# A change to a kernel

A Trainium2 kernel in raw Bass. Each change is traced through the code before it is run; then its result is given, and at the end why.

## The inputs

From the reference program:

~~~python
D_MODEL = 1024
BATCH = 1
SEQ = 256
DEPTH = 2
N_A_LAYERS = DEPTH // 2
N_B_LAYERS = DEPTH - N_A_LAYERS
POOL_WINDOWS = (2, 4, 8, 16)
N_POOL_GROUPS = len(POOL_WINDOWS)
POOL_GROUP = D_MODEL // N_POOL_GROUPS
HEAD_DIM = 64
N_HEADS = D_MODEL // HEAD_DIM
MOBA_BLOCK = 256
MOBA_TOPK = 3
Q_BLOCK = 128
NUM_BUCKETS = 32
MAX_DISTANCE = 128
D_FF = -(-8 * D_MODEL // (3 * 256)) * 256
EPS = 1e-6
N_MIXERS = 4
N_HEADS_GROUP = D_MODEL // (N_MIXERS * HEAD_DIM)
GROUP_WIDTH = N_HEADS_GROUP * HEAD_DIM
MIX_WIDTH = N_MIXERS * GROUP_WIDTH
Q_BLK = 128
GRID_W = 64
NA_ROWS = 8
NA_COLS = 16
DIFF_QK_DIM = HEAD_DIM // 2
DIL_PATTERNS = ((128, 1), (512, 4), (2048, 16))
MLA_Q_RANK = D_MODEL // 4
MLA_KV_RANK = D_MODEL // 8
MLA_NOPE = HEAD_DIM
MLA_ROPE = HEAD_DIM // 2
MLA_V = HEAD_DIM
ROPE_THETA = 10000.0
T5_BUCKETS = 32
T5_MAX_DIST = 1024
T5_HEADS = 2 * N_HEADS_GROUP
D_FF_2 = ((8 * D_MODEL + 3 * 256 - 1) // (3 * 256)) * 256
_drawn_inputs = setup_inputs
def setup_inputs(seed=0):
    out = dict(first_inputs(seed))
    for name, value in second_inputs(seed + 1).items():
        if name != "x":
            out[name + "_2"] = value
    return out
def setup_inputs(seed=0):
    import zlib
    import numpy as np
    out = dict(_drawn_inputs(seed))
    spreads = {}
    factors = {'kv_norm': 2.668, 'na_rpb_2': 4.45, 'mla_q_norm_2': 8.0, 'mla_kv_norm_2': 6.864}
    for name, (base, spread) in spreads.items():
        noise = np.random.default_rng([zlib.crc32(name.encode()), seed]).standard_normal(out[name].shape)
        drawn = base * np.exp(spread * noise) if base else spread * noise
        out[name] = __import__('jax').numpy.asarray(drawn.astype(out[name].dtype))
    for name, factor in factors.items():
        out[name] = (out[name] * factor).astype(out[name].dtype)
    return out
~~~

## The kernel

This version passes the check below. Parts that the changes do not touch are left out, as marked.

~~~python
import math
from contextlib import ExitStack
import numpy as np
import concourse.bass as bass
from concourse import mybir
F32 = mybir.dt.float32
F32R = mybir.dt.float32r
ALU = mybir.AluOpType
ACT = mybir.ActivationFunctionType
AX_X = mybir.AxisListType.X
P = 128
T = 256
D = 1024
TT = T // P
KC = D // P
# ... lines 16 to 25 left out
IDLE_MATMULS = (10, 5, 6, 5)
HD = 64
NBUCKET = 32
SEQ_D = 2 * T
MLA_QR, MLA_KVR, ROPE = 256, 128, 32
# ... lines 31 to 34 left out
BAND_W = P + 32
T5_ROW = 64
POOL_U = 0
FFN_U = [1, 50, 99, 148]
# ... lines 39 to 57 left out
def shape_constants():
# ... lines 59 to 86 left out
    first = np.clip(c - 8, 0, 48)[:, None]
    inside = (c[None, :] >= first) & (c[None, :] < first + 16)
    out["c_nmask"] = np.tile(np.where(inside, 0, NEG).astype(f)[:, ::-1], (2, 1))
    half = ROPE // 2
# ... lines 91 to 142 left out
def bass_two_stacks(nc, a, c, out):
    ctx = ExitStack()
    with ctx:
        def sb(name, shape, dt=F32):
            return ctx.enter_context(nc.sbuf_tensor(name, shape, dt))
        def sem(name):
            return ctx.enter_context(nc.semaphore(name))
# ... lines 150 to 152 left out
        x = sb("x", [P, TT, D])
        xn = sb("xn", [P, TT, D])
        gains = sb("gains", [P, 2, D])
        h_both = sb("h_both", [P, KC, 2, T], F32R)
        h_hi, h_lo = h_both[:, :, 0, :], h_both[:, :, 1, :]
# ... lines 158 to 162 left out
        vg = sb("vg", [P, 2, TT, 4 * HD])
# ... lines 164 to 168 left out
        ssq = sb("ssq", [P, TT, 2])
        usq = sb("usq", [P, TT])
# ... lines 171 to 179 left out
        msm = sb("msm", [P, TT, 2])
        tables = sb("tables", [T5_ROW + NBUCKET + 1, 24])
        gcol = sb("gcol", [P, KC])
        nmask = sb("nmask", [P, 64])
        rope = sb("rope", [P, T])
        rope_tok = sb("rope_tok", [P, TT, 2 * ROPE])
        krt = sb("krt", [P, TT, 2, ROPE])
# ... lines 187 to 194 left out
        band = band_flat[:, 0:4 * BAND_W]
        band_s = [band_flat[:, 4 * BAND_W:8 * BAND_W], band_flat[:, 8 * BAND_W:8 * BAND_W + 4 * P]]
# ... lines 197 to 199 left out
        pool_y = pr[:, 0:4, :, :].rearrange("p i a b -> p i (a b)")
# ... lines 201 to 213 left out
            return xn[:, 0, t * LAT_W:(t + 1) * LAT_W]
        latT_hi, latT_lo = o_hi[:, 0:3, :], o_hi[:, 3:6, :]
        ropet = pt[:, 2:4, :]
        dno = xn[:, 0, 0:HALF]
        dfm = xn[:, 1, 0:HALF]
        dsquare = xn[:, 0, HALF:D]
        x_gained = pr[:, 0:4, :, :].rearrange("p (t i) a b -> p t (i a b)", t=TT)
        bias_moba = bias[:, 0:16 * T].rearrange("p (h k) -> p h k", h=16)
        bias_diff = bias[:, 0:4 * 384].rearrange("p (h k) -> p h k", h=4)
        bias_dil = bias[:, 1536:3072].rearrange("p (h k) -> p h k", h=4)
        bias_na = bias[:, 3072:5120].rearrange("p (q h k) -> p q h k", q=2, h=4)
# ... lines 225 to 236 stand in the diff
        layer_in = [sem("layer_in0"), sem("layer_in1")]
        gains_in = [sem("gains_in0"), sem("gains_in1")]
        band_in = sem("band_in")
        scratch_out, bias_in, bias2_in, na_in = sem("scratch_out"), sem("bias_in"), sem("bias2_in"), sem("na_in")
        na_ready = sem("na_ready")
        diff_low, diff_in = sem("diff_low"), [sem("diff_in%d" % k) for k in range(4)]
        near_low, near_in = sem("near_low"), sem("near_in")
        consts_set, pad_set, vec_done, vec_out = sem("consts_set"), sem("pad_set"), sem("vec_done"), sem("vec_out")
        x_ready, squares, msq_ready, rstd_ready = sem("x_ready"), sem("squares"), sem("msq_ready"), sem("rstd_ready")
        xn_ready, xT_ready, hT_hi, hT_lo = sem("xn_ready"), sem("xT_ready"), sem("hT_hi"), sem("hT_lo")
        acc_ready = sem("acc_ready")
        scaled_ready = sem("scaled_ready")
        gate_sum, up_sum = sem("gate_sum"), sem("up_sum")
        silu_ready, glu_ready, act_hi, act_ready = sem("silu_ready"), sem("glu_ready"), sem("act_hi"), sem("act_ready")
        act_tile0 = sem("act_tile0")
        gate_up_tile0, act_transposed = sem("gate_up_tile0"), sem("act_transposed")
        proj_out, pair_tile0 = sem("proj_out"), sem("pair_tile0")
        key_half, keys_out = sem("key_half"), sem("keys_out")
        scores, maxed, exped, summed, normed = sem("scores"), sem("maxed"), sem("exped"), sem("summed"), sem("normed")
        transposed, pt_ready, pv_done = sem("transposed"), sem("pt_ready"), sem("pv_done")
        out_hi, out_lo = sem("out_hi"), sem("out_lo")
        mla_sq, mla_ms, mla_rs, mla_lat, mla_t, mla_tT, mla_tL = (sem("mla_sq"), sem("mla_ms"), sem("mla_rs"),
                                                          sem("mla_lat"), sem("mla_t"), sem("mla_tT"), sem("mla_tL"))
        latent_tile0 = sem("latent_tile0")
        mla_g, mla_rope, mla_qk, mla_copied = sem("mla_g"), sem("mla_rope"), sem("mla_qk"), sem("mla_copied")
        d_sq, d_red, d_ms, d_rs, d_n = sem("d_sq"), sem("d_red"), sem("d_ms"), sem("d_rs"), sem("d_n")
        d_copied, d_turned, d_back, d_hi = sem("d_copied"), sem("d_turned"), sem("d_back"), sem("d_hi")
        lam_r, lam_x, lam_done, vchain = sem("lam_r"), sem("lam_x"), sem("lam_done"), sem("vchain")
        pool_d, rpb_in, ones_set, zeros_set, warmed = sem("pool_d"), sem("rpb_in"), sem("ones_set"), sem("zeros_set"), sem("warmed")
        fin, stored = sem("fin"), sem("stored")
# ... lines 267 to 273 left out
        LAST_U = {1: POOL_U, 2: FFN_U[0] + 32, 3: MOBA_U + 15, 4: FFN_U[1] + 32, 6: MIX_U[0] + 15,
                  7: FFN_U[2] + 32, 8: MIX_U[1] + 15, 9: FFN_U[3] + 32}
# ... lines 276 to 289 left out
        for l in range(2):
            i0, q0, _ = stage_items(l)
            nt = 0
            for ev in mix_script():
                if ev[0] == "T":
                    first = item_of_head(ev[1])
                    for i in range(first, first + (2 if 8 <= ev[1] < 12 else 1)):
# ... lines 297 to 323 left out
        def k8(w, c0, width=FB):
# ... lines 325 to 353 left out
        def _(sp):
            def load(src, n, b=0, slot=None):
                if not (isinstance(n, int) and n < SLOTS and isinstance(b, int)):
                    sp.wait_ge(lo_ready, n - 2 + 3 * b)
# ... lines 358 to 361 left out
            def load_gain(j):
                if j >= 2:
# ... lines 364 to 366 left out
                    else:
                        sp.wait_ge(xn_ready, 4 * XN_NO[prev] + 4)
# ... lines 369 to 430 left out
            def load_layer(l):
                n = MIX_U[l] + UP_U
                sp.wait_ge(lo_ready, n - 2)
                wuq, wuk, wuv = up_weights(raw, l)
                u = a["w_uq_2"][l].rearrange("(k p) (h n) -> p k h n", p=P, h=4)
                for k in range(2):
                    for lo, hi, at in ((0, MLA_D, 0), (80, 96, 96), (64, 80, 112)):
                        sp.dma_start(wuq[:, k, :, at:at + hi - lo], u[:, k, :, lo:hi]).then_inc(layer_in[l], 16)
# ... lines 439 to 489 left out
        def _(pool):
# ... lines 491 to 497 left out
            def rsqrt(version):
                for t in range(TT):
# ... lines 500 to 512 left out
            def load_diff(n, items, done):
                to, order = (o_lo, (diff_hi, diff_hi, diff_lo, diff_lo)) if n == 5 else (o_hi, (diff_hi, diff_lo, diff_hi, diff_lo))
                for i in items:
                    c_, r = (i - 8) // 4, (i - 8) % 4
                    for b, part in enumerate(order):
                        pool.dma_start(to[32 * b:32 * b + 32, DIFF_SLOT[i - 8], :],
                                       part[n][32 * r:32 * r + 32, c_, :]).then_inc(done, 16)
# ... lines 520 to 540 left out
            for t in range(TT):
# ... lines 542 to 551 left out
        def _(act):
            def split(n, b=0):
                s = slot_of(n)
                act.wait_ge(raw_in[s], 16 * (n // SLOTS + 1 + b))
                if not (isinstance(b, int) and n + 3 * b < SLOTS):
                    act.wait_ge(units_used, n - 2 + 3 * b)
                w = width_of(n) if isinstance(n, int) else UNIT
                act.activation(whi[:, s, 0:w], raw[:, s, 0:w], ACT.Copy).then_inc(hi_ready, 1)
            def square(version, t, h, count=1):
# ... lines 561 to 566 left out
                    act.wait_ge(squares, part_no(version, t, h))
                act.activation(junk[:, :], x[:, t, h * HALF:(h + 1) * HALF], ACT.Square, scale=1.0 / 32,
                               accum_out=ssq[:, t, h:h + 1]).then_inc(squares, count)
            def h_out(j, t, h):
                dst = o_hi if j == 3 else h_hi
                act.wait_ge(xT_ready, 4 * (HT_NO[j] - 1) + 2 * t + h + 1)
                act.activation(dst[:, 4 * h:4 * h + 4, t * P:(t + 1) * P],
                               bank[2 * t + h][:, :].rearrange("p (c k) -> p c k", c=4), ACT.Copy).then_inc(hT_hi, 1)
            def norm(j, square_too=True, late_split=None, by_tile=False):
                by_tile = by_tile or late_split is not None
                for t in range(TT):
                    for h in range(2):
# ... lines 579 to 584 stand in the diff
                            h_out(j, 0, h)
                for t in range(1 if by_tile else 0, TT):
                    for h in range(2):
                        h_out(j, t, h)
            def ffn(f):
                u0, e0, g0 = FFN_U[f], NB * f, (NB - 1) * f
                norm([1, 4, 7, 9][f], late_split=u0 + 1, by_tile=True)
                if f == 0:
                    act.wait_ge(vec_done, 1)
                    act.activation(vecs[0:24, :], bank[6][0:24, :], ACT.Copy).then_inc(vec_out, 1)
                split(u0 + 2)
                if f == 0:
# ... lines 597 to 599 left out
                def first_silu(t):
# ... lines 601 to 606 left out
                    i = act.activation(pr[:, 0, t, :], bank[ACC[t]][:, pair_cols(FFN_U[f])[0]], ACT.Silu)
                    if t:
                        i.then_inc(silu_ready, 1)
                def first_act_hi():
                    act.wait_ge(act_transposed, f + 1)
                    act.activation(o_hi[:, 0:2, :], bank[ACC[2]][:, :].rearrange("p (c k) -> p c k", c=2), ACT.Copy).then_inc(act_hi, 1)
# ... lines 613 to 638 left out
            def proj_copy(no, n, dst, bk, scale=1.0):
                act.wait_ge(units_used, n + 1)
                act.activation(dst, bk, ACT.Copy, scale=scale).then_inc(proj_out, 1)
            def exps(i, item, biased, width0=T):
                act.wait_ge(maxed, i + 1)
                s = i % 8
                for q in range(2):
                    w = width0 if q == 0 else T
                    src = pr[:, s, q, 0:w] if biased else bank[i % 2][:, q * T:q * T + w]
                    e = act.activation(pr[:, s, q, 0:w], src, ACT.Exp, bias=negmax[:, s, q:q + 1],
                                       scale=-1.0 if biased else 1.0, accum_out=psumrow[:, s, q:q + 1])
                e.then_inc(exped, 1)
            def pt_copy(q, head, width):
# ... lines 652 to 654 left out
                act.activation(pt[:, head % 4, 0:width], bank[2 + q % 2][:, 0:width], ACT.Copy).then_inc(pt_ready, 1)
            def o_copy(no, nheads, bk, chunk):
                act.wait_ge(pv_done, nheads)
                act.activation(o_hi[:, chunk:chunk + 2, :], bank[bk][:, :].rearrange("p (c k) -> p c k", c=2),
                               ACT.Copy).then_inc(out_hi, 1)
            act.wait_ge(zeros_set, 1)
            act.activation(junk[:, 0:T], o_lo[:, 0, :].bitcast(F32), ACT.Square).then_inc(warmed, 1)
            act.wait_ge(warmed, 1)
            act.dma_start(band, c["c_band"].rearrange("p g n -> p (g n)")).then_inc(band_in, 16)
            for t in range(TT):
                square(0, t, 0, 2)
            act.wait_ge(gain_turned, 1)
            act.activation(gcol[:, :], bank[7][:, 0:KC], ACT.Copy).then_inc(gcol_ready, 1)
            def pool_whi(part):
# ... lines 669 to 683 stand in the diff
                if k == "kv_h":
                    norm(2, late_split=MOBA_U + 1)
                elif k == "q_h":
                    norm(3, False)
                elif k == "split":
                    split(MOBA_U + ev[1])
                elif k == "proj" and ev[1] < 12:
                    n = ev[1]
                    bk = bank[6 if n == 2 else 4 + n % 2]
                    if n in MOBA_V:
                        if n == 10:
                            act.wait_ge(pv_done, 8)
                        act.wait_ge(pair_tile0, n // 10 + 1)
                        for t in range(TT):
                            if t:
                                act.wait_ge(units_used, MOBA_U + n + 1)
                            i = act.activation(vg[:, :, t, :], bank[4 + t if n == 1 else 5 - t][:, :].rearrange("p (a n) -> p a n", a=2), ACT.Copy)
                        i.then_inc(proj_out, 2)
                    elif n in MOBA_Q:
                        g = MOBA_Q.index(n)
                        proj_copy(n, MOBA_U + n, qall[:, 2 * g:2 * g + 2, :].rearrange("p a b -> p (a b)"), bk[:, :], HD ** -0.5)
# ... lines 705 to 712 left out
            def mix(l):
# ... lines 714 to 716 left out
                if l == 0:
                    done = [16]
                    def square_x(t, h):
# ... lines 720 to 723 left out
                        act.activation(junk[:, :], x[:, t, h * HALF:(h + 1) * HALF], ACT.Square, scale=1.0 / 32,
                                       accum_out=ssq[:, t, h:h + 1]).then_inc(squares, 1)
                        done[0] += 1
                    def square_gained(t):
# ... lines 728 to 730 left out
                        act.activation(xn[:, t, :], x_gained[:, t, :], ACT.Square, scale=1.0 / 32,
# ... lines 732 to 747 left out
                for ev in mix_script():
# ... lines 749 to 754 left out
                    elif k == "proj":
                        n = ev[1]
                        bk = bank[mix_bank(n)]
                        if n < 11:
# ... lines 759 to 765 left out
                            scale = 1.0
                            if kind == 1:
                                scale = (ROPE if g == 1 else HD) ** -0.5
# ... lines 769 to 785 left out
                    elif k == "mla_T":
                        act.wait_ge(small_in, 15 * 16)
                        act.wait_ge(mla_t, l + 1)
                        for cc in range(3):
                            e = act.activation(latT_hi[:, cc, :], bank[cc // 2][:, (cc % 2) * T:(cc % 2 + 1) * T], ACT.Copy,
                                               scale=mlag[:, l, cc:cc + 1])
                        e.then_inc(mla_tT, 1)
                    elif k == "residual":
                        if l == 0:
                            for t in range(TT):
                                act.wait_ge(rstd_ready, tile_no(5, t) + 1)
                                for h in range(2):
                                    cols = slice(h * HALF, (h + 1) * HALF)
                                    act.activation(x[:, t, cols], x_gained[:, t, cols], ACT.Copy, scale=rstd[:, t:t + 1]).then_inc(x_ready, 1)
                    elif k == "mla_G":
# ... lines 801 to 808 left out
                        act.activation(vg[:, 0].rearrange("p a b -> p (a b)"), bank[6][:, :], ACT.Copy).then_inc(mla_copied, 1)
# ... lines 810 to 814 left out
                    elif k == "diff_copy":
                        act.wait_ge(pv_done, hd0 + 12)
                        act.activation(dfm, bank[6][:, :], ACT.Copy).then_inc(d_copied, 1)
                    elif k == "diff_stats":
                        act.wait_ge(d_turned, l + 1)
                        act.activation(dsquare, bank[7][:, :], ACT.Square, scale=HD ** -0.5).then_inc(d_sq, 1)
                    elif k == "diff_T":
                        act.wait_ge(d_back, l + 1)
                        act.wait_ge(lam_done, 2)
                        act.activation(o_hi[:, 2:4, :], bank[1][:, :].rearrange("p (c k) -> p c k", c=2),
                                       ACT.Copy, scale=subln_s[:, l:l + 1]).then_inc(d_hi, 1)
# ... lines 826 to 836 left out
        def _(dve):
# ... lines 838 to 842 left out
            def split(n, b=0):
                s = slot_of(n)
                dve.wait_ge(hi_ready, n + 1 + 3 * b)
                w = width_of(n) if isinstance(n, int) else UNIT
                dve.tensor_tensor(wlo[:, s, 0:w], raw[:, s, 0:w], whi[:, s, 0:w].bitcast(F32), ALU.subtract).then_inc(lo_ready, 1)
            def add_residual(version, t, h):
                if (t, h) == (1, 1):
                    dve.wait_ge(units_used, LAST_U[version] + 1)
                else:
                    dve.wait_ge(acc_ready, 3 * ACC_NO[version] + 2 * t + h + 1)
# ... lines 853 to 857 left out
            def mean_square(version, t):
                dve.wait_ge(squares, part_no(version, t, 1) + 1)
                if version:
                    dve.wait_ge(rstd_ready, tile_no(version - 1, t) + 1)
                dve.tensor_scalar(msq[:, t:t + 1], ssq[:, t, 0:1], ssq[:, t, 1:2], EPS, ALU.add, ALU.add).then_inc(msq_ready, 1)
            def normalise(j, t, h):
                if (t, h) == (0, 0):
                    dve.wait_ge(gains_in[j % 2], 16 * (j // 2 + 1))
                dve.wait_ge(rstd_ready, tile_no(NORM_X[j], t) + 1)
                if j in XN_NO and XN_NO[j] > 1:
                    dve.wait_ge(xT_ready, 4 * (HT_NO[j] - 2) + 2 * t + 2)
                cols = slice(h * HALF, (h + 1) * HALF)
                dst = x if j == 5 else xn
                done = x_ready if j == 5 else fin if j == 10 else xn_ready
                dve.scalar_tensor_tensor(out=dst[:, t, cols], in0=x[:, t, cols], scalar=rstd[:, t:t + 1],
                                         in1=gains[:, j % 2, cols], op0=ALU.mult, op1=ALU.mult).then_inc(done, 1)
            def h_lo_out(j, t, h):
                dst, hi = (o_lo, o_hi) if j == 3 else (h_lo, h_hi)
                dve.wait_ge(hT_hi, 4 * HT_NO[j] + 2 * t + h + 1)
                cols = (slice(None), slice(4 * h, 4 * h + 4), slice(t * P, (t + 1) * P))
                dve.tensor_tensor(dst[cols], bank[2 * t + h][:, :].rearrange("p (c k) -> p c k", c=4),
                                  hi[cols].bitcast(F32), ALU.subtract).then_inc(hT_lo, 1)
            def split_part(n, part, of):
                s = slot_of(n)
                width = width_of(n) // of
                cols = slice(part * width, (part + 1) * width)
                if part == 0:
                    dve.wait_ge(hi_ready, n + 1)
                i = dve.tensor_tensor(wlo[:, s, cols], raw[:, s, cols], whi[:, s, cols].bitcast(F32), ALU.subtract)
                if part == of - 1:
                    i.then_inc(lo_ready, 1)
            def split_half(n, part):
                split_part(n, part, 2)
            def kv_norm():
# ... lines 892 to 894 left out
                mean_square(2, 0)
                normalise(2, 0, 0)
                normalise(2, 0, 1)
# ... lines 898 to 903 left out
                mean_square(2, 1)
                normalise(2, 1, 0)
                normalise(2, 1, 1)
# ... lines 907 to 909 left out
            def mixer_norm():
# ... lines 911 to 913 left out
                mean_square(7, 0)
                normalise(8, 0, 0)
                normalise(8, 0, 1)
# ... lines 917 to 921 left out
                mean_square(7, 1)
                normalise(8, 1, 0)
                normalise(8, 1, 1)
                split(MIX_U[1] + 1)
                h_lo_out(8, 1, 0)
                h_lo_out(8, 1, 1)
            def lambdas():
                dve.wait_ge(small_in, 15 * 16)
                for l in range(2):
                    for r in range(2):
                        dve.tensor_tensor_reduce(lam_in[:, l, 64 * r:64 * r + 32], lam_in[:, l, 64 * r:64 * r + 32],
                                                 lam_in[:, l, 64 * r + 32:64 * r + 64], 1.0, 0.0, ALU.mult, ALU.add,
                                                 lam_s[:, l, r:r + 1]).then_inc(lam_r, 1)
                for l in range(2):
                    init = 0.8 - 0.6 * math.exp(-0.3 * l)
                    dve.wait_ge(lam_x, l + 1)
# ... lines 938 to 943 stand in the diff
                def pool_scale(t, h):
                    no = 2 * t + h
# ... lines 946 to 955 stand in the diff
                    xs = x[:, t, h * HALF:(h + 1) * HALF]
                    dve.wait_ge(pool_out, no + 1)
                    dve.tensor_tensor(xs, xs, pool_y[:, no, :], ALU.add).then_inc(x_ready, 1)
                def first_norm():
                    pool_scale(0, 0)
# ... lines 961 to 971 stand in the diff
                    h_lo_out(1, 0, 1)
                    mean_square(1, 1)
                    split_part(u0, 0, 4)
                    normalise(1, 1, 0)
                    normalise(1, 1, 1)
                    for part in range(1, 4):
                        split_part(u0, part, 4)
                    h_lo_out(1, 1, 0)
                    h_lo_out(1, 1, 1)
                    split(u0 + 1)
                def later_norm():
                    add_residual(NORM_X[j], 0, 0)
                    add_residual(NORM_X[j], 0, 1)
                    mean_square(NORM_X[j], 0)
                    normalise(j, 0, 0)
                    normalise(j, 0, 1)
# ... lines 988 to 991 left out
                    mean_square(NORM_X[j], 1)
                    normalise(j, 1, 0)
                    normalise(j, 1, 1)
# ... lines 995 to 1004 left out
                def first_glu():
                    for t in range(TT):
                        if t == 0:
                            dve.wait_ge(silu_ready, e0 + 1)
                        i = dve.tensor_tensor(pr[:, 1, t, :], pr[:, 0, t, :], bank[ACC[t]][:, pair_cols(FFN_U[f])[1]], ALU.mult)
                    i.then_inc(glu_ready, 1)
                def first_act_lo():
                    dve.wait_ge(act_hi, e0 + 1)
                    dve.tensor_tensor(o_lo[:, 0:2, :], bank[ACC[2]][:, :].rearrange("p (c k) -> p c k", c=2),
                                      o_hi[:, 0:2, :].bitcast(F32), ALU.subtract).then_inc(act_ready, 1)
                def halves(bk):
                    return banks[:, bk:bk + 2, :].rearrange("p j (a t) -> p j t a", a=2)
# ... lines 1017 to 1024 left out
                def glu(b, par):
# ... lines 1026 to 1028 left out
                    dve.tensor_tensor(act32, sil, up32.rearrange("p a b -> p (a b)"), ALU.mult).then_inc(glu_ready, 1)
# ... lines 1030 to 1036 left out
                    dve.tensor_tensor(lo, act32, hi.bitcast(F32), ALU.subtract).then_inc(act_ready, 1)
                def last_glu():
# ... lines 1039 to 1044 left out
                    for t in range(TT):
                        tok = slice(t * P, (t + 1) * P)
                        i = dve.tensor_reduce(up3[:, :, tok], halves(2)[:, :, tok, :], AX_X, ALU.add)
                        if t == 0:
                            then_wait(i)
                            then_wait(dve.tensor_tensor(act3[:, :, tok], sil3[:, :, tok], up3[:, :, tok], ALU.mult))
                            then_wait(dve.tensor_copy(o_hi[:, 0:2, tok], act3[:, :, tok]))
                        else:
                            i.then_inc(up_sum, 1)
                            dve.wait_ge(up_sum, g0 + b)
                            dve.tensor_tensor(act3[:, :, tok], sil3[:, :, tok], up3[:, :, tok], ALU.mult).then_inc(glu_ready, 1)
# ... lines 1056 to 1058 left out
                        dve.tensor_tensor(o_lo[:, 0:2, tok], act3[:, :, tok], o_hi[:, 0:2, tok].bitcast(F32),
                                          ALU.subtract).then_inc(act_ready if t else act_tile0, 1)
# ... lines 1061 to 1101 left out
            def normal(i, width0=T, lam=None):
# ... lines 1103 to 1105 left out
                if lam is None:
                    for q in range(2):
                        w = width0 if q == 0 else T
                        e = dve.tensor_scalar(pr[:, s, q, 0:w], pr[:, s, q, 0:w], rsum[:, s, q:q + 1], None, ALU.mult)
                    e.then_inc(normed, 1)
                else:
                    then_wait(dve.tensor_scalar(rsum[:, s, :], rsum[:, s, :], lam, None, ALU.mult))
                    dve.wait_ge(normed, i)
                    for q in range(2):
                        e = dve.scalar_tensor_tensor(out=pr[:, s - 1, q, :], in0=pr[:, s, q, :], scalar=rsum[:, s, q:q + 1],
                                                     in1=pr[:, s - 1, q, :], op0=ALU.mult, op1=ALU.add)
                    e.then_inc(normed, 1)
            def o_low(no, bk, chunk):
                dve.wait_ge(out_hi, no + 1)
                dve.tensor_tensor(o_lo[:, chunk:chunk + 2, :], bank[bk][:, :].rearrange("p (c k) -> p c k", c=2),
                                  o_hi[:, chunk:chunk + 2, :].bitcast(F32), ALU.subtract).then_inc(out_lo, 1)
# ... lines 1122 to 1125 left out
            def scaled_band(t):
# ... lines 1127 to 1129 left out
                if t == 0:
                    dve.tensor_scalar(band_s[0], band, rstd[:, 0:1], None, ALU.mult).then_inc(xn_ready, 2)
                    return
                src = band.rearrange("p (g n) -> p g n", g=4)
                dst = band_s[1].rearrange("p (g n) -> p g n", g=4)
                for to, at, width in ((0, P + 16, 16), (16, 16, P - 16)):
                    dve.tensor_scalar(dst[:, :, to:to + width], src[:, :, at:at + width], rstd[:, 1:2], None, ALU.mult).then_inc(xn_ready, 1)
            def second_half_square(t):
                dve.wait_ge(x_in[t], 16)
                dve.tensor_tensor_reduce(xn[:, 1, t * HALF:(t + 1) * HALF], x[:, t, HALF:], x[:, t, HALF:], 1.0 / D, 0.0,
                                         ALU.mult, ALU.add, ssq[:, t, 1:2]).then_inc(last_square, 1)
            second_half_square(0)
            dve.wait_ge(last_square, 1)
            mean_square(0, 0)
            scaled_band(0)
# ... lines 1145 to 1166 stand in the diff
                if k == "kv_h":
                    kv_norm()
                elif k == "q_norm":
                    for t in range(TT):
                        for h in range(2):
                            normalise(3, t, h)
                elif k == "q_h":
                    for t in range(TT):
                        for h in range(2):
                            h_lo_out(3, t, h)
                elif k == "split" and ev[1] < 17:
                    split(MOBA_U + ev[1])
# ... lines 1179 to 1202 left out
            def final_norm_1():
                gx, gz = gains[:, 1, :], gains[:, 0, :]
                def scaled(t, h):
# ... lines 1206 to 1209 left out
                    dve.tensor_tensor(x_gained[:, t, cols], x[:, t, cols], gx[:, cols], ALU.mult).then_inc(scaled_ready, 1)
                def mean_squares(t):
# ... lines 1212 to 1216 left out
                    dve.tensor_scalar(msq[:, 6 + t:7 + t], msq[:, t:t + 1], EPS, usq[:, t:t + 1], ALU.mult, ALU.add).then_inc(msq_ready, 1)
                def mixer_input(t, h):
# ... lines 1219 to 1223 left out
                    dve.scalar_tensor_tensor(out=xn[:, t, cols], in0=x_gained[:, t, cols], scalar=rstd[:, 6 + t:7 + t],
                                             in1=gz[:, cols], op0=ALU.mult, op1=ALU.mult).then_inc(xn_ready, 1)
# ... lines 1226 to 1245 left out
            def mix(l):
# ... lines 1247 to 1252 left out
                for ev in mix_script():
# ... lines 1254 to 1320 left out
                    elif k == "near_low":
                        n = ev[1]
                        dve.wait_ge(proj_out, p0 + n - 1)
                        dve.scalar_tensor_tensor(out=near_lo[l][n].bitcast(F32R).rearrange("p a b -> p (a b)"), in0=bank[mix_bank(n)][:, :],
                                                 scalar=1.0 if n == 2 else HD ** -0.5,
                                                 in1=near_hi[n].rearrange("p a b -> p (a b)"),
                                                 op0=ALU.mult, op1=ALU.subtract).then_inc(near_low, 1)
# ... lines 1328 to 1333 left out
                    elif k == "diff_low":
                        n = ev[1]
                        dve.wait_ge(proj_out, p0 + n - 1)
                        dve.scalar_tensor_tensor(out=diff_lo[n].bitcast(F32R).rearrange("p a b -> p (a b)"), in0=bank[mix_bank(n)][:, :],
                                                 scalar=1.0 if n == 5 else ROPE ** -0.5,
                                                 in1=diff_hi[n].rearrange("p a b -> p (a b)"),
                                                 op0=ALU.mult, op1=ALU.subtract).then_inc(diff_low, 1)
# ... lines 1341 to 1345 left out
                    elif k == "diff_norm":
                        dve.wait_ge(d_rs, l + 1)
                        dve.tensor_tensor(dno.rearrange("p (g n) -> p g n", n=HD), bank[7][:, :].rearrange("p (g n) -> p g n", n=HD),
                                          drs[:, :].unsqueeze(2).broadcast_to([P, 8, HD]), ALU.mult).then_inc(d_n, 1)
                    elif k == "diff_T":
                        dve.wait_ge(d_hi, l + 1)
                        dve.scalar_tensor_tensor(out=o_lo[:, 2:4, :].rearrange("p a b -> p (a b)"), in0=bank[1][:, :],
                                                 scalar=subln_s[:, l:l + 1],
                                                 in1=o_hi[:, 2:4, :].bitcast(F32).rearrange("p a b -> p (a b)"),
                                                 op0=ALU.mult, op1=ALU.subtract).then_inc(out_lo, 1)
# ... lines 1356 to 1369 left out
        def _(pe):
            def three(dst, ahi, alo, bhi, blo, first, last):
                pe.matmul(dst, ahi, bhi, start=first, stop=False)
                pe.matmul(dst, ahi, blo, start=False, stop=False)
                return pe.matmul(dst, alo, bhi, start=False, stop=last)
# ... lines 1375 to 1407 left out
            def first_feature_major(n, bk, src, j):
                hi, lo = w8(n)
                pe.wait_ge(lo_ready, n + 1)
                for kc in range(KC):
                    if kc % 4 == 0:
                        pe.wait_ge(hT_hi, 4 * HT_NO[j] + 3 + kc // 4)
# ... lines 1414 to 1419 left out
            def latent_pass(u0, t, h, w, kcs, first=False, last=False, j=None):
                for kc in kcs:
                    if j is not None and kc % 4 == 0:
                        pe.wait_ge(hT_hi, 4 * HT_NO[j] + 2 * t + kc // 4 + 1)
# ... lines 1424 to 1426 left out
            def latents(u0, j, done):
                pe.wait_ge(hi_ready, u0 + 2)
                latent_pass(u0, 0, h_hi, whi, range(KC), first=True, j=j)
                if j == 6:
                    pe.wait_ge(lo_ready, u0 + 1)
# ... lines 1432 to 1435 left out
                else:
                    pe.wait_ge(lo_ready, u0 + 1)
# ... lines 1438 to 1444 left out
                pe.wait_ge(lo_ready, u0 + 2)
                latent_pass(u0, 0, h_hi, wlo, range(LAT_K, KC), last=True).then_inc(done, 1)
                wait_h(j, 1)
                latent_pass(u0, 1, h_lo, whi, range(KC))
                latent_pass(u0, 1, h_hi, wlo, range(KC), last=True).then_inc(units_used, 2)
            def tile_pass(dst, t, h, w, first=False, last=False, kcs=range(KC)):
                for kc in kcs:
                    mm = pe.matmul(dst, h[:, kc, tile(t)], w[:, kc, :], start=(first and kc == 0), stop=(last and kc == KC - 1))
                return mm
            def pair_pass(n, bk, t, h, w, j=None, first=False, last=False):
                for kc in range(KC):
                    if first and kc % 4 == 0:
                        pe.wait_ge(hT_hi, 4 * HT_NO[j] + 2 * t + kc // 4 + 1)
                    mm = pe.matmul(bank[bk][:, :], h[:, kc, tile(t)], pair_of(w, n, kc),
                                   start=(first and kc == 0), stop=(last and kc == KC - 1))
                return mm
            def first_pair(n, bks, j, tile0_done):
                cols = pair_cols(n)
                pe.wait_ge(hi_ready, n + 2)
                pair_pass(n, bks[0], 0, h_hi, whi, j, first=True)
                wait_h(j, 0)
                pair_pass(n, bks[0], 0, h_lo, whi)
                pe.wait_ge(lo_ready, n + 1)
                tile_pass(bank[bks[0]][:, cols[0]], 0, h_hi, w8(n)[1], kcs=range(0, 4))
                transposes(j, 1, (0,))
                tile_pass(bank[bks[0]][:, cols[0]], 0, h_hi, w8(n)[1], kcs=range(4, KC))
                transposes(j, 1, (1,))
                pair_pass(n, bks[1], 1, h_hi, whi, j, first=True)
                pe.wait_ge(lo_ready, n + 2)
                tile_pass(bank[bks[0]][:, cols[1]], 0, h_hi, w8(n + 1)[1], last=True).then_inc(tile0_done, 1)
                wait_h(j, 1)
                pair_pass(n, bks[1], 1, h_lo, whi)
                pair_pass(n, bks[1], 1, h_hi, wlo, last=True).then_inc(units_used, 2)
            def last_two_by_tile(n, chunks, ready, j):
                for t in range(TT):
                    for i in range(2):
                        if t == 0:
                            pe.wait_ge(lo_ready, n + i + 1)
# ... lines 1483 to 1486 left out
            def token_major(n, bk, col, width, t, src, wcols):
                hi, lo = w8(n)
                for kc in range(KC):
                    mm = three(bank[bk][:, col:col + width], src[0][:, kc, t * P:(t + 1) * P], src[1][:, kc, t * P:(t + 1) * P],
                               hi[:, kc, wcols], lo[:, kc, wcols], kc == 0, kc == KC - 1)
                return mm
            def residual(n, chunks, src, first, last, tiles=range(TT), before_last=None):
                hi, lo = w2(n)
                for t in tiles:
                    for h in range(2):
                        if before_last is not None and h:
                            transposes(before_last, 0)
                        for k in range(2):
                            mm = three(bank[ACC[2 * t + h]][:, :], src[0][:, chunks + k, t * P:(t + 1) * P],
                                       src[1][:, chunks + k, t * P:(t + 1) * P], hi[:, k, h * HALF:(h + 1) * HALF],
                                       lo[:, k, h * HALF:(h + 1) * HALF], first and k == 0, last and k == 1)
                        if last and (t, h) != (1, 1):
                            mm.then_inc(acc_ready, 1)
# ... lines 1505 to 1507 left out
            def transposes(j, t, hs=range(2)):
                for h in hs:
                    pe.wait_ge(xn_ready, 4 * XN_NO[j] + 2 * t + h + 1)
                    if HT_NO[j] == 3:
                        pe.wait_ge(hT_lo, 4 * 2 + 2 * t + h + 1)
# ... lines 1513 to 1516 left out
            H = (h_hi, h_lo)
            O = (o_hi, o_lo)
            ALL = slice(0, T)
            def tile(t):
                return slice(t * P, (t + 1) * P)
            def wait_h(j, t):
                pe.wait_ge(hT_lo, 4 * HT_NO[j] + 2 * t + 2)
            def multiply_zeros(n, bk):
                for _i in range(n):
                    pe.matmul(bank[bk][:, :], o_lo[:, 0, 0:P], o_lo[:, 0:2, :], start=True, stop=True)
            pe.wait_ge(zeros_set, 1)
            multiply_zeros(IDLE_MATMULS[0], 6)
            pe.wait_ge(ident_in, 16)
# ... lines 1530 to 1565 stand in the diff
                g0 = (NB - 1) * f
                if f == 0:
                    transposes(j, 0)
                if f == 0:
                    banks_ = (ACC[0], ACC[1])
                    pe.wait_ge(hi_ready, u0 + 2)
                    pair_pass(u0, banks_[0], 0, h_hi, whi, j, first=True)
                    wait_h(j, 0)
                    pair_pass(u0, banks_[0], 0, h_lo, whi)
                    transposes(j, 1)
                    pair_pass(u0, banks_[1], 1, h_hi, whi, j, first=True)
                    pe.wait_ge(lo_ready, u0 + 1)
                    tile_pass(bank[banks_[0]][:, pair_cols(u0)[0]], 0, h_hi, w8(u0)[1])
                    wait_h(j, 1)
                    pair_pass(u0, banks_[1], 1, h_lo, whi)
                    pe.wait_ge(lo_ready, u0 + 2)
                    tile_pass(bank[banks_[0]][:, pair_cols(u0)[1]], 0, h_hi, w8(u0 + 1)[1], last=True).then_inc(gate_up_tile0, 1)
                    pair_pass(u0, banks_[1], 1, h_hi, wlo, last=True).then_inc(units_used, 2)
                else:
                    first_pair(u0, (ACC[0], ACC[1]), j, gate_up_tile0)
                def first_act_transposes():
                    pe.wait_ge(glu_ready, e0 + 1)
                    for jj in range(2):
                        for t in range(TT):
                            mm = pe.transpose(bank[ACC[2]][:, jj * T + t * P:jj * T + (t + 1) * P],
                                              pr[:, 1, t, jj * P:(jj + 1) * P], ident[:, :])
                    mm.then_inc(act_transposed, 1)
                def gate_up(b, off):
                    for u, summed in enumerate((gate_sum, up_sum)):
                        pe.wait_ge(lo_ready, u0 + 3 * b + u)
# ... lines 1596 to 1600 left out
                def down(b, par, k, first=False, last=False):
                    pe.wait_ge(act_ready, e0 + b + 1)
                    pe.wait_ge(lo_ready, k + 1)
                    used_slot = (u0 + 1) if not last else (u0 + 3 * NB - 1)
                    return residual(used_slot, 2 * par, O, first, last)
                gate_up(1, 1)
                used(down(0, 0, u0 + 4, first=True))
# ... lines 1608 to 1614 left out
                for t in range(TT):
                    if t == 0:
                        pe.wait_ge(act_ready, e0 + b)
                    pe.wait_ge(lo_ready, u0 + 2 + 3 * b + t)
# ... lines 1619 to 1621 left out
                    if t == 0:
                        pe.wait_ge(act_tile0, f + 1)
                        pe.wait_ge(lo_ready, u0 + 3 + 3 * b)
# ... lines 1625 to 1643 left out
            def transpose_head(q, i, causal):
                if q >= 2:
                    pe.wait_ge(pt_ready, q - 1)
                at = 0
# ... lines 1648 to 1670 left out
            for ev in moba_script():
# ... lines 1672 to 1674 left out
                elif k == "tile":
# ... lines 1676 to 1679 left out
                    else:
                        pe.wait_ge(proj_out, 6)
                        pe.wait_ge(lo_ready, MOBA_U + n + 2)
                        value_tile(MOBA_U + n, 5, 0).then_inc(pair_tile0, 1)
                elif k == "unit":
                    n = ev[1]
                    u = MOBA_U + n
                    if n < 14:
                        pe.wait_ge(lo_ready, u + 1)
# ... lines 1689 to 1745 left out
            def mix(l):
# ... lines 1747 to 1754 left out
                for ev in mix_script():
                    k = ev[0]
                    if k == "unit":
                        n = ev[1]
                        u = ring(l, n)
                        bk = mix_bank(n)
                        if 1 <= n < 13:
                            pe.wait_ge(lo_ready, u + 1)
# ... lines 1763 to 1796 left out
                    elif k == "mla_G":
                        pe.wait_ge(mla_tL, l + 1)
                        pe.wait_ge(lo_ready, u0 + UP_U + 1)
# ... lines 1800 to 1859 left out
                    elif k == "tile":
                        n, t = ev[1:]
                        if t == 0:
                            pe.wait_ge(lo_ready, ring(l, n) + 1)
# ... lines 1864 to 1911 left out
~~~

## The check

Each version is built for the chip and then run in the instruction-level simulator with its race detector on. The run must end, and the outputs must be finite and agree with the reference within bounds. A version can fail by a data race, a semaphore race, a deadlock, NaN or inf, wrong values, a read of memory that it has not written, or a refusal by the build. The simulator fills memory that was never written with NaN and refuses most reads of bytes that still belong to an earlier tile.

## Change 1, to the kernel above

~~~diff
--- before.py
+++ after.py
@@ -225,12 +225,14 @@
         banks = ctx.enter_context(nc.psum_tensor("bank", [P, 8, HALF], F32))
         bank = [banks[:, i, :] for i in range(8)]
         ACC = [4, 5, 6, 7]
+        POOL_ACC = [4, 5, 2, 3]
         vec_dram = nc.dram_tensor("vec_scratch", [24, SEQ_D], F32, kind="Internal")
         rpb_dram = nc.dram_tensor("rpb_scratch", [120, P], F32, kind="Internal")
         raw_in = [sem(f"raw_in{i}") for i in range(SLOTS)]
         hi_ready, lo_ready, units_used = sem("hi_ready"), sem("lo_ready"), sem("units_used")
         x_in = [sem("x_in0"), sem("x_in1")]
         small_in, scale_in, ident_in = sem("small_in"), sem("scale_in"), sem("ident_in")
+        pool_t0_hi, pool_t0_lo = sem("pool_t0_hi"), sem("pool_t0_lo")
         pool_w_in, pool_hi, pool_lo, pool_out = sem("pool_w_in"), sem("pool_hi"), sem("pool_lo"), sem("pool_out")
         gain_turned, gcol_ready, last_square = sem("gain_turned"), sem("gcol_ready"), sem("last_square")
         table_in, onehot_in = sem("table_in"), sem("onehot_in")
@@ -579,6 +581,8 @@
                         if square_too:
                             square(NORM_X[j], t, h)
                     if t == 0 and by_tile:
+                        if j == 1:
+                            split(FFN_U[0])
                         if late_split is not None:
                             split(late_split)
                         for h in range(2):
@@ -669,15 +673,26 @@
                 act.wait_ge((pool_w_in, raw_in[0])[part], 16)
                 cols = slice(part * UNIT // 2, (part + 1) * UNIT // 2)
                 act.activation(whi[:, 0, cols], raw[:, 0, cols], ACT.Copy).then_inc((pool_hi, hi_ready)[part], 1)
+            def pool_t0_h_hi(g):
+                act.wait_ge(pool_d, g + 1)
+                for k in range(2):
+                    i = act.activation(h_hi[:, 2 * g + k, 0:P], bank[g][:, k * P:(k + 1) * P], ACT.Copy, scale=gcol[:, 2 * g + k:2 * g + k + 1])
+                i.then_inc(pool_t0_hi, 1)
+            def pool_t1_h_hi(half):
+                act.wait_ge(pool_d, 4 + half + 1)
+                for k in range(4):
+                    c_ = 4 * half + k
+                    i = act.activation(h_hi[:, c_, P:2 * P], bank[6 + half][:, k * P:(k + 1) * P], ACT.Copy, scale=gcol[:, c_:c_ + 1])
+                i.then_inc(hT_hi, 2)
             act.wait_ge(gcol_ready, 1)
-            for k in range(4):
-                if k % 2 == 0:
-                    pool_whi(k // 2)
-                act.wait_ge(pool_d, k + 1)
-                for c_ in (2 * k, 2 * k + 1):
-                    i = act.activation(h_hi[:, c_, :], bank[k][:, (c_ % 2) * T:(c_ % 2 + 1) * T], ACT.Copy, scale=gcol[:, c_:c_ + 1])
-                i.then_inc(hT_hi, 1)
-            split(1)
+            pool_t0_h_hi(0)
+            pool_t0_h_hi(1)
+            pool_whi(0)
+            pool_t0_h_hi(2)
+            pool_t0_h_hi(3)
+            pool_whi(1)
+            pool_t1_h_hi(0)
+            pool_t1_h_hi(1)
             ffn(0)
             for ev in moba_script():
                 k = ev[0]
@@ -938,6 +953,22 @@
                     dve.tensor_scalar(neglam[:, l:l + 1], lam_e[:, l, 1:2], lam_e[:, l, 0:1], -init, ALU.subtract, ALU.add)
                     dve.tensor_scalar(subln_s[:, l:l + 1], subln[:, l:l + 1], 1.0 - init, None, ALU.mult).then_inc(lam_done, 1)
                 dve.wait_ge(lam_done, 2)
+            def pool_t0_h_lo(g):
+                dve.wait_ge(pool_t0_hi, g + 1)
+                for k in range(2):
+                    c_ = 2 * g + k
+                    i = dve.scalar_tensor_tensor(out=h_lo[:, c_, 0:P], in0=bank[g][:, k * P:(k + 1) * P],
+                                                 scalar=gcol[:, c_:c_ + 1], in1=h_hi[:, c_, 0:P].bitcast(F32),
+                                                 op0=ALU.mult, op1=ALU.subtract)
+                i.then_inc(pool_t0_lo, 1)
+            def pool_t1_h_lo(half):
+                dve.wait_ge(hT_hi, 2 * half + 2)
+                for k in range(4):
+                    c_ = 4 * half + k
+                    i = dve.scalar_tensor_tensor(out=h_lo[:, c_, P:2 * P], in0=bank[6 + half][:, k * P:(k + 1) * P],
+                                                 scalar=gcol[:, c_:c_ + 1], in1=h_hi[:, c_, P:2 * P].bitcast(F32),
+                                                 op0=ALU.mult, op1=ALU.subtract)
+                i.then_inc(hT_lo, 2)
             def ffn(f):
                 u0, e0, g0 = FFN_U[f], NB * f, (NB - 1) * f
                 j = [1, 4, 7, 9][f]
@@ -946,10 +977,10 @@
                     if no == 0:
                         dve.wait_ge(scale_in, 16)
                     if no < 3:
-                        dve.wait_ge(acc_ready, (1, 3, 2)[no])
+                        dve.wait_ge(acc_ready, (1, 2, 3)[no])
                     else:
                         dve.wait_ge(units_used, POOL_U + 1)
-                    dve.tensor_tensor(pool_y[:, no, :], bank[ACC[no]][:, :],
+                    dve.tensor_tensor(pool_y[:, no, :], bank[POOL_ACC[no]][:, :],
                                       pt[:, h, :], ALU.mult).then_inc(pool_out, 1)
                 def pool_add(t, h):
                     no = 2 * t + h
@@ -961,11 +992,13 @@
                     pool_add(0, 0)
                     pool_scale(0, 1)
                     pool_add(0, 1)
+                    pool_t1_h_lo(0)
+                    mean_square(1, 0)
+                    pool_t1_h_lo(1)
+                    normalise(1, 0, 0)
                     pool_scale(1, 0)
-                    mean_square(1, 0)
+                    normalise(1, 0, 1)
                     pool_add(1, 0)
-                    normalise(1, 0, 0)
-                    normalise(1, 0, 1)
                     pool_scale(1, 1)
                     pool_add(1, 1)
                     h_lo_out(1, 0, 0)
@@ -1145,22 +1178,19 @@
             second_half_square(1)
             dve.wait_ge(last_square, 2)
             mean_square(0, 1)
+            dve.wait_ge(gcol_ready, 1)
+            pool_t0_h_lo(0)
             scaled_band(1)
             def pool_wlo(part):
                 dve.wait_ge((pool_hi, hi_ready)[part], 1)
                 cols = slice(part * UNIT // 2, (part + 1) * UNIT // 2)
                 dve.tensor_tensor(wlo[:, 0, cols], raw[:, 0, cols], whi[:, 0, cols].bitcast(F32),
                                   ALU.subtract).then_inc((pool_lo, lo_ready)[part], 1)
-            dve.wait_ge(gcol_ready, 1)
-            for k in range(4):
-                if k % 2 == 0:
-                    pool_wlo(k // 2)
-                dve.wait_ge(hT_hi, k + 1)
-                for c_ in (2 * k, 2 * k + 1):
-                    i = dve.scalar_tensor_tensor(out=h_lo[:, c_, :], in0=bank[k][:, (c_ % 2) * T:(c_ % 2 + 1) * T],
-                                                 scalar=gcol[:, c_:c_ + 1], in1=h_hi[:, c_, :].bitcast(F32),
-                                                 op0=ALU.mult, op1=ALU.subtract)
-                i.then_inc(hT_lo, 1)
+            pool_t0_h_lo(1)
+            pool_wlo(0)
+            pool_t0_h_lo(2)
+            pool_t0_h_lo(3)
+            pool_wlo(1)
             ffn(0)
             for ev in moba_script():
                 k = ev[0]
@@ -1530,36 +1560,41 @@
             pe.wait_ge(gains_in[0], 16)
             pe.transpose(bank[7][:, 0:KC], gain_rows, ident[0:KC, 0:KC]).then_inc(gain_turned, 1)
             multiply_zeros(IDLE_MATMULS[1], 6)
-            for s in range(TT):
-                width, stride, at = (P, P, P) if s else (P + 16, BAND_W, 0)
-                pe.wait_ge(xn_ready, 2 * s + 2)
-                for g in range(4):
-                    for k in range(2):
-                        mm = pe.matmul(bank[g][:, k * T + at:k * T + at + width], x[:, s, g * 256 + k * P:g * 256 + (k + 1) * P],
-                                       band_s[s][:, g * stride:g * stride + width],
-                                       start=(s == 0 and k == 0), stop=(s == 1 and k == 1), skip_group_check=True)
-                    if s:
-                        mm.then_inc(pool_d, 1)
+            def window(bk, col, s, c_, at, width, first, last):
+                return pe.matmul(bank[bk][:, col:col + width], x[:, s, c_ * P:(c_ + 1) * P], band_s[s][:, at:at + width],
+                                 start=first, stop=last, skip_group_check=True)
+            pe.wait_ge(xn_ready, 2)
+            for g in range(4):
+                for k in range(2):
+                    mm = window(g, k * P, 0, 2 * g + k, g * BAND_W, P, k == 0, k == 1)
+                mm.then_inc(pool_d, 1)
+            pe.wait_ge(gcol_ready, 1)
+            for half in range(2):
+                for k in range(4):
+                    window(6 + half, k * P, 0, 4 * half + k, (2 * half + k // 2) * BAND_W + P, 16, k == 0, False)
+            pe.wait_ge(xn_ready, 4)
+            for half in range(2):
+                for k in range(4):
+                    mm = window(6 + half, k * P, 1, 4 * half + k, (2 * half + k // 2) * P, P, False, k == 3)
+                mm.then_inc(pool_d, 1)
             hi, lo = w8(POOL_U)
-            for t, g in ((0, 0), (1, 0), (0, 1), (1, 1), (0, 2), (0, 3), (1, 2), (1, 3)):
-                if t == 0:
-                    if g % 2 == 0:
-                        pe.wait_ge((pool_lo, lo_ready)[g // 2], 1)
-                    pe.wait_ge(hT_lo, g + 1)
+            for t, g in ((0, 0), (0, 1), (0, 2), (0, 3), (1, 0), (1, 1), (1, 2), (1, 3)):
+                if t == 0 and g % 2 == 0:
+                    pe.wait_ge((pool_lo, lo_ready)[g // 2], 1)
+                pe.wait_ge((pool_t0_lo, hT_lo)[t], g + 1)
                 for k in range(2):
-                    mm = three(bank[ACC[2 * t + g // 2]][:, (g % 2) * 256:(g % 2) * 256 + 256],
+                    mm = three(bank[POOL_ACC[2 * t + g // 2]][:, (g % 2) * 256:(g % 2) * 256 + 256],
                                h_hi[:, 2 * g + k, tile(t)], h_lo[:, 2 * g + k, tile(t)],
                                hi[:, 2 * g + k, :], lo[:, 2 * g + k, :], k == 0, k == 1)
                 if g % 2 and (t, g) != (1, 3):
                     mm.then_inc(acc_ready, 1)
             used(mm)
-            multiply_zeros(IDLE_MATMULS[2], 3)
+            multiply_zeros(IDLE_MATMULS[2], 0)
             pe.wait_ge(ones_set, 2)
             pe.wait_ge(table_in, 32)
             pe.wait_ge(onehot_in, 16)
-            pe.wait_ge(pool_out, 3)
             pe.matmul(bank[6][0:24, :], tables[:, :], onehots, start=True, stop=True).then_inc(vec_done, 1)
-            multiply_zeros(IDLE_MATMULS[3], 3)
+            multiply_zeros(IDLE_MATMULS[3], 0)
             def ffn(f):
                 u0, e0 = FFN_U[f], NB * f
                 j = [1, 4, 7, 9][f]
~~~

### Trace

1. Inventory, in diff order.
- Setup: `POOL_ACC = [4, 5, 2, 3]`, and new semaphores `pool_t0_hi`, `pool_t0_lo`.
- ACT norm: for j=1, `split(FFN_U[0])` moves in after the tile 0 squares.
- ACT pool part: `h_hi` is made per tile. Tile 0 comes from banks 0-3 and increments `pool_t0_hi`; tile 1 comes from banks 6 and 7 and increments `hT_hi` by 2.
- DVE: `pool_t0_h_lo` and `pool_t1_h_lo` are defined.
- DVE `pool_scale`: the waits become (1,2,3) and the read bank is `POOL_ACC[no]`.
- DVE `first_norm`: the order changes and the tile 1 lows go in.
- DVE prologue: `pool_t0_h_lo(0)` goes before `scaled_band(1)`; the others interleave with `pool_wlo`.
- PE: the window products are split by tile, the pool projection runs tile 0 then tile 1, idle products target bank 0, and `pool_out` 3 is no longer awaited.

2. Do the window products still give the same sums? Formerly s=0 wrote columns 0..143 of each T-wide chunk. Now g=0, k=0 writes bank 0 columns 0..127 with band columns 0..127; k=1 writes columns 128..255 with start False. The k=0 start cleared the bank's bits, so k=1 overwrites. The spill for half=0, k=0 uses band column `0*BAND_W + P`, width 16, into bank 6 columns 0..15. For half=1, k=3 it uses g=3, bank 7 columns 384..399. Then s=1 without start, width 128: the Trainium skill's PSUM page says bits set add and bits clear overwrite, so columns 0..15 add and 16..127 overwrite. Chunk `4*half+k` belongs to group `2*half + k//2`, matching both band offsets. The values are the same.

3. Operands: `band_s[1]` has stride P per group and PE awaits `xn_ready` 4, while `scaled_band(0)` gives 2 and the two pieces of `scaled_band(1)` give 1 each. `band_s[0]` is complete at 2. Each product stays inside one bank, at most 128 columns from column 384.

4. Could bank 7 be hit while ACT reads the turned gain? The spill products follow `pe.wait_ge(gcol_ready, 1)`, which the ACT copy of `bank[7][:, 0:KC]` increments. Bank 6 held only PE's own zero products. Banks 0-3 have no printed earlier reader.

5. Readers against PE in the early phase. `pool_d` is 1..4 after banks 0..3, each bank finished before its increment. ACT waits g+1, then DVE waits `pool_t0_hi` g+1, so the two engines take a bank in turn. `pool_d` 5 closes bank 6 and 6 closes bank 7; ACT waits `4 + half + 1`, and DVE waits `hT_hi` 2 or 4. No bank is shared at one time.

6. `gcol` is read by DVE: `dve.wait_ge(gcol_ready, 1)` now stands before `pool_t0_h_lo(0)`. ACT keeps its own wait before `pool_t0_h_hi(0)`.

7. Does the DVE prologue deadlock? `pool_t0_h_lo(0)` needs `pool_t0_hi` 1, which needs `pool_d` 1, which needs `xn_ready` 2 from `scaled_band(0)`. ACT reaches that point after its version 0 squares and the gain copy, whose transpose PE issues before the windows. Then `scaled_band(1)` gives `xn_ready` 4. `pool_h_hi(1)`, `pool_whi(0)`, 2, 3, `pool_whi(1)` on ACT pair with the DVE order lo(1), wlo(0), lo(2), lo(3), wlo(1). No DVE prologue wait asks for PE's tile 1 work.

8. Pool projection waits. Tile 0, g=0: `pool_lo` 1 and `pool_t0_lo` 1. g=2: `lo_ready` 1 and `pool_t0_lo` 3. g=3: 4. Tile 1: `hT_lo` 1, 2 are met by the +2 of half 0, which covers chunks 0..3, hence g=0 and 1. Values 3 and 4 are met by half 1, covering g=2 and 3. The early threshold 1 is harmless, as one increment brings 2.

9. Banks 2 and 3 as targets for tile 1: their prior readers are `pool_t0_h_hi/lo(2,3)`. PE passed `pool_t0_lo` 4 at (0,3), before (1,0). Closed by that wait. Banks 4 and 5 have no prior user in the printed part.

10. `acc_ready`: (0,1) gives 1 for bank 4, (0,3) gives 2 for bank 5, (1,1) gives 3 for bank 2, and (1,3) gives `units_used`. `pool_scale` no 0,1,2 wait 1,2,3 and read banks 4,5,2; no 3 reads bank 3 after `POOL_U + 1`. The total stays 3, so `3 * ACC_NO` is intact.

11. `first_norm` as a chain: after `pool_add(0,1)`, `pool_t1_h_lo(0)` needs ACT's bank 6 copy, which needs `pool_d` 5. ACT issues it before `ffn(0)`, so its wait on x squares cannot block it. `mean_square(1,0)` needs squares that ACT makes from `x_ready` of adds (0,0) and (0,1), before the moved `split(1)`. The guards of those squares in lines 561 to 566 are left out. `pool_t1_h_lo(1)` comes before any DVE wait for `acc_ready` 3. `pool_scale(1,0)` needs tile 1 g=0,1, which need `hT_lo` 2, already given. ACT then blocks in `h_out(1,0,h)` on transposes needing `xn_ready` 5 and 6; the second follows `pool_scale(1,0)`, which has no ACT dependency. Progress holds.

12. Is `x` overwritten while windows read it? `pool_add(0,0)` follows `acc_ready` 1. The TensorE page says matmuls complete in program order, and all windows of both tiles precede the projection. Safe.

13. Counts: `hT_hi` gets 2+2=4 and `hT_lo` 2+2=4, as before, so `4 * HT_NO` formulas for j=1 hold. `hi_ready` is still 1 for pool, 2 for unit 1, 3 for unit 2. `split_part(u0,0,4)` waits 2 and the first pair waits 3; both come.

14. The lost `pool_out` 3 guarded bank 6 when it was ACC[2]. Its readers now are `pool_t1_h_hi(0)` and `pool_t1_h_lo(0)`, awaited through `hT_lo` before the vec product. Idle products go to bank 0, whose readers ended by `pool_t0_lo` 1; bank 3 would have carried live data, and is avoided.

15. `transposes(1, 1)` target banks 2 and 3, now holding pool sums. They await `xn_ready` 7 and 8 from `normalise(1,1,h)`, which DVE issues after `pool_add(1,1)` waited for `pool_out` 4. Thus both scales are finished. `transposes(1,0)` target 0 and 1, long drained. `pair_pass` into bank 4 follows tile 0 transposes, after `pool_add(0,1)` waited for `pool_out` 2; bank 5 likewise.

16. Is `h_hi`/`h_lo` rewritten too early? `h_out(1,...)` waits `xT_ready`, made by transposes after all pool products; `h_lo_out` waits on `hT_hi` 5 and up. Bank 7's later residual use comes long after `hT_lo` 4.

17. Weighing: no fault found. The riskiest new access is tile 1 transposes overwriting `POOL_ACC[2:4]`, closed by the `xn_ready` wait behind `pool_out` 4. What remains is unseen aliases and guards in omitted lines. The forecast is a pass.

Verdict before the run: it passes the check (chance of passing: 88 in 100).

### Result

The version passed the check. It also gave the right result on a Trainium2 chip.

## Why change 1 passed

A near version failed with a data race:

~~~text
PsumBankConflict: PSUM bank conflict (core 0): PE WRITE(bank) and the earlier Activation READ(bank) both use PSUM bank 7, partitions 0-31, and nothing orders them: the earlier instruction is Activation instruction #5 and engine PE is only synchronized with Activation instructions through #3.
Prior Instruction I-703 : ACT Activation wait:S[gain_turned]>=1 out=[dt.float32@gcol_set:[[8, 128], [1, 8]]] in=[dt.float32@bank_set+3584:[[4096, 128], [1, 8]], 0, 1, 0] func=ActivationFunctionType.Copy  update:S[gcol_ready]++1
[cut]
~~~

From that version to this one:

~~~diff
--- before.py
+++ after.py
@@ -1569,4 +1569,5 @@
                     mm = window(g, k * P, 0, 2 * g + k, g * BAND_W, P, k == 0, k == 1)
                 mm.then_inc(pool_d, 1)
+            pe.wait_ge(gcol_ready, 1)
             for half in range(2):
                 for k in range(4):
~~~

The tight spot is bank 7. ACT reads it in `act.activation(gcol[:, :], bank[7][:, 0:KC], ACT.Copy).then_inc(gcol_ready, 1)`, and the new tile 1 window products use `6 + half`, so half 1 writes that bank. The only wait between PE's gain transpose and the tile 0 windows, `pe.wait_ge(xn_ready, 2)`, is met by DVE's `scaled_band(0)` and says nothing of ACT's copy. The eight products into banks 0 to 3 need no more. Before the spill products, `pe.wait_ge(gcol_ready, 1)` orders PE behind the copy.

The near version differs by that line alone. Its message names an Activation read at `bank_set+3584`, which is 7 x 512, with eight columns and update `gcol_ready`: exactly this copy. The PE write is likely the first spill product of half 1, whose record is cut. The deciding rule, which the message applies to bank 7, partitions 0-31, is that two engines may not use one bank and quadrant unordered; the skill's PSUM page adds that different addresses do not help.

Elsewhere, banks 2 and 3 are reused after `pool_t0_lo` reaches 4. Tile 1 transposes into them wait for `xn_ready` 7 and 8, issued behind `pool_out` 4.

The trace in hindsight. The forecast was right. Step 4 decided the case: it named the bank 7 copy and the `gcol_ready` wait that the near version lacks. The last step ranked the tile 1 transposes as riskier; that access is indeed closed, but the near run broke at step 4's place.

Step 11 is false in "which has no ACT dependency": `pool_scale(1, 0)` waits for `acc_ready` 3, which needs `hT_lo` 2 and so ACT's `pool_t1_h_hi(0)`. ACT issued that before `ffn(0)`, so progress still holds. Step 7's "`pool_h_hi(1)`" should be `pool_t0_h_hi(1)`.

The bank targets of `transposes` in step 15 and the guards of the squares in step 11 rest partly on left-out lines; the pass settles both for the checker.

To carry over. When a reordering gives matmuls a PSUM bank that another engine read earlier for an unrelated small copy, find a wait that covers that copy before the first write, such as one on the copy's own semaphore, since a wait on the output of a different engine that had not itself waited for the copy does not order it.
